# A change to a kernel

A Trainium2 kernel in Tile. Each change is traced through the code before it is run; then its result is given, and at the end why.

## The inputs

From the reference program:

~~~python
D_MODEL = 2048
BATCH = 1
SEQ = 256
DEPTH = 1
HEAD_DIM = 128
D_MIX = D_MODEL
POOL_WIDTH = D_MIX // 4
N_POOL_GROUPS = 4
POOL_GROUP_DIM = POOL_WIDTH // N_POOL_GROUPS
POOL_WINDOWS = (2, 4, 8, 16)
ATTN_WIDTH = D_MIX // 2
N_ATTN_HEADS = ATTN_WIDTH // HEAD_DIM
LRU_WIDTH = D_MIX - POOL_WIDTH - ATTN_WIDTH
N_LRU_BLOCKS = 4
LRU_BLOCK_DIM = LRU_WIDTH // N_LRU_BLOCKS
LRU_CONV_WIDTH = 4
LRU_C = 8.0
D_FF = ((8 * D_MODEL // 3 + 255) // 256) * 256
FFN_CONV_WIDTH = 3
Q_BLOCK = 128
N_IN = POOL_WIDTH + 3 * ATTN_WIDTH + N_ATTN_HEADS + 2 * LRU_WIDTH
EPS = 1e-6
DEPTH_2 = 2
CHUNK = 64
N_MEM = 256
N_BRANCH = 4
BRANCH_WIDTH = D_MODEL // 4
N_HEADS = BRANCH_WIDTH // HEAD_DIM
IDX_HEADS = 8
IDX_DIM = 64
TOPK_MAX = 256
ROPE_BASE = 10000.0
W = BRANCH_WIDTH
SPLIT_SIZES = (W, W, W, W, IDX_HEADS * IDX_DIM, IDX_DIM, IDX_HEADS,
               W, W, W, W,
               W, W, W, W,
               W, W,
               N_BRANCH * D_MODEL)
def setup_inputs(seed=0):
    out = dict(first_inputs(seed))
    for name, value in second_inputs(seed + 1).items():
        if name != "x":
            out[name + "_2"] = value
    return out
def setup_inputs(seed=0):
    import zlib
    import numpy as np
    out = dict(_drawn_inputs(seed))
    spreads = {}
    factors = {'lru_conv_b': 4.928,
     'lru_ba': 23.192,
     'lru_bi': 8.0,
     'ffn_conv_b': 7.256,
     'qk_norm_g_2': 8.0,
     'ret_norm_g_2': 5.935,
     'hgrn_norm_g_2': 5.833}
    for name, (base, spread) in spreads.items():
        noise = np.random.default_rng([zlib.crc32(name.encode()), seed]).standard_normal(out[name].shape)
        drawn = base * np.exp(spread * noise) if base else spread * noise
        out[name] = jnp.asarray(drawn.astype(out[name].dtype))
    for name, factor in factors.items():
        out[name] = (out[name] * factor).astype(out[name].dtype)
    return out
~~~

## The kernel

This version passes the check below. Parts that the changes do not touch are left out, as marked.

~~~python
import math
from contextlib import ExitStack
import numpy as np
import concourse.bass as bass
import concourse.tile as tile
from concourse import mybir
from concourse._compat import with_exitstack
F32 = mybir.dt.float32
F32R = mybir.dt.float32r
I32 = mybir.dt.int32
AF = mybir.ActivationFunctionType
ALU = mybir.AluOpType
AX = mybir.AxisListType
D = 2048
S = 256
EPS = 1e-6
NF = 44
HEADS = 4
QK = 128 ** -0.5
_COLS = [
    ("c", 16), ("g_mix", 16), ("g_ffn", 16), ("lam", 4), ("lcw", 16), ("lcb", 4), ("lba", 4), ("lbi", 4),
    ("psc", 4), ("fcw", 3 * NF), ("fcb", NF), ("bf", 8),
    ("ng", 32), ("qkg", 8), ("retg", 8), ("hgg", 8), ("lbl", 8), ("badac", 64),
]
_OFF = {}
_o = 0
for _n, _w in _COLS:
    _OFF[_n] = _o
    _o += _w
NCOLS = _o
CH_IN2 = ["cf", "cq", "ci", "cz", "aq", "ak", "av", "az", "qi", "bq", "bk", "bv", "bz", "mq", "mz"]
OFF_IN2 = {
    "aq": 0, "ak": 512, "av": 1024, "az": 1536, "qi": 2048, "bq": 2632, "bk": 3144, "bv": 3656, "bz": 4168,
    "cf": 4680, "ci": 5192, "cq": 5704, "cz": 6216, "mq": 6728, "mz": 7240,
}
NT4 = 30
NT2 = 5
LEVELS = [1, 2, 4, 8, 16, 32, 64]
@with_exitstack
def tile_body(ctx, tc, a, out, parts=("b1", "l0", "l1")):
    nc = tc.nc
    V, A, G, PE = nc.vector, nc.scalar, nc.gpsimd, nc.tensor
    const = ctx.enter_context(tc.tile_pool(name="const", bufs=1))
    big = ctx.enter_context(tc.tile_pool(name="big", bufs=NT4))
    raw_p = ctx.enter_context(tc.tile_pool(name="raw", bufs=3))
    wt_p = ctx.enter_context(tc.tile_pool(name="wt", bufs=3))
    t2_p = ctx.enter_context(tc.tile_pool(name="t2", bufs=NT2))
    sm_p = ctx.enter_context(tc.tile_pool(name="sm", bufs=24))
    ps_g = ctx.enter_context(tc.tile_pool(name="ps_g", bufs=4, space=bass.MemoryType.PSUM))
    ps_s = ctx.enter_context(tc.tile_pool(name="ps_s", bufs=4, space=bass.MemoryType.PSUM))
    def t4(shape, name, dt=F32):
        return big.tile([128] + list(shape), dt, tag="t4", name=name)
    def t2(shape, name, dt=F32):
        return t2_p.tile([128] + list(shape), dt, tag="t2", name=name)
    def sm(n, name):
        return sm_p.tile([128, n], F32, tag="sm", name=name)
    def pg(shape, name):
        return ps_g.tile([128] + list(shape), F32, tag="g", name=name)
    def pss(shape, name):
        return ps_s.tile([128] + list(shape), F32, tag="s", name=name)
    def mm(o, l, r, start, stop):
        PE.matmul(o, l, r, start=start, stop=stop, skip_group_check=True)
    cols = const.tile([128, NCOLS], F32, name="cols")
    kc = const.tile([128, 7 * 128], F32, name="kc")
    rope_c = const.tile([128, 2, 2, 128], F32, name="rope_c")
    nc.sync.dma_start(cols, a["cols"])
    nc.sync.dma_start(kc, a["kc"])
    def col(name, i=0, n=1):
        o = _OFF[name] + i
        return cols[:, o:o + n]
    ident = kc[:, 0:128]
    tri = kc[:, 128:256]
    ones = kc[:, 256:384]
    cmask = kc[:, 384:640]
    shift = kc[:, 640:896]
    half = const.tile([128, 8], F32, name="half")
    V.memset(half, -0.5)
    x = [const.tile([128, 2, 512], F32, name=f"x{i}") for i in range(4)]
    for i in range(4):
        nc.sync.dma_start(x[i], a["x"][i])
    nc.sync.dma_start(rope_c, a["rope"])
    P_DMA = 600
    P_SPLIT = 150
    def raw_load(src, shape):
        r = raw_p.tile([128] + list(shape), F32, tag="raw", name="raw")
        with tc.high_priority(offset=P_DMA):
            nc.sync.dma_start(r, src)
        return r
    def split(src, shape):
        h = wt_p.tile([128] + list(shape), F32R, tag="wh", name="wh")
        l = wt_p.tile([128] + list(shape), F32R, tag="wl", name="wl")
        with tc.high_priority(offset=P_SPLIT):
            A.activation(h, src, AF.Copy)
            V.tensor_tensor(l, src, h.bitcast(F32), ALU.subtract)
        return h, l
    def weights(src, nk):
        for g in range(0, nk, 4):
            r = raw_load(src[:, g:g + 4, :], [4, 512])
            for j in range(0, 4, 2):
                h, l = split(r[:, j:j + 2, :], [2, 512])
                for i in range(2):
                    yield g + j + i, h[:, i, :], l[:, i, :]
    def gemm_x(act, src, nk, name, step=None, w=512):
        ps = [pg([512], f"{name}{t}") for t in range(2)]
        for k, h, l in weights(src, nk):
            xh, xl = act(k)
            for t in range(2):
                ts = slice(t * 128, t * 128 + 128)
                mm(ps[t], xh[:, ts], h, k == 0, False)
                mm(ps[t], xh[:, ts], l, False, False)
                mm(ps[t], xl[:, ts], h, False, k == nk - 1)
            if step is not None and k % 4 == 3:
                step()
        return ps
    def gemm_w(act, src, nk, name, step=None):
        ps = [pg([2, 256], f"{name}{t}") for t in range(2)]
        for k, h, l in weights(src, nk):
            xh, xl = act(k)
            for b in range(4):
                o = ps[b // 2][:, b % 2, :]
                bs = slice(b * 128, b * 128 + 128)
                mm(o, h[:, bs], xh, k == 0 and b % 2 == 0, False)
                mm(o, l[:, bs], xh, False, False)
                mm(o, h[:, bs], xl, False, k == nk - 1)
            if step is not None and k % 4 == 3:
                step()
        return ps
    class Act:
        def __init__(self, n, name):
            self.hi = [None] * n
            self.lo = [None] * n
            self.name = name
        def alloc(self, i):
            if self.hi[i] is None:
                self.hi[i] = t4([4, 256], f"{self.name}h{i}", F32R)
                self.lo[i] = t4([4, 256], f"{self.name}l{i}", F32R)
        def __call__(self, k):
            return self.hi[k // 4][:, k % 4, :], self.lo[k // 4][:, k % 4, :]
        def parts(self, k, n):
            self.alloc(k // 4)
            s = slice(k % 4, k % 4 + n)
            return self.hi[k // 4][:, s, :], self.lo[k // 4][:, s, :]
    def act_from(dst, k, n, src, scale=None):
        h, l = dst.parts(k, n)
        if scale is None:
            A.activation(h, src, AF.Copy)
            V.tensor_tensor(l, src, h.bitcast(F32), ALU.subtract)
        else:
            A.activation(h, src, AF.Copy, scale=scale)
            V.scalar_tensor_tensor(l, src, scale, h.bitcast(F32), op0=ALU.mult, op1=ALU.subtract)
    def chunk_to_act(dst, c, xc, scale):
        for j in range(2):
            p = pss([2, 256], "tp")
            for i in range(2):
                f = (2 * j + i) * 128
                for t in range(2):
                    PE.transpose(p[:, i, t * 128:t * 128 + 128], xc[:, t, f:f + 128], ident)
            k = 4 * c + 2 * j
            s = scale(k)
            if isinstance(s, float):
                act_from(dst, k, 2, p, s)
            else:
                for i in range(2):
                    act_from(dst, k + i, 1, p[:, i:i + 1, :], scale(k + i))
    def rsqrt(dst, ss, n, mul, add):
        v = sm(n, "rsv")
        G.tensor_scalar(v, ss, mul, add, op0=ALU.mult, op1=ALU.add)
        G.tensor_tensor(dst, v, half[:, 0:n], ALU.pow)
    def sumsq_x(name):
        q = sm(8, name)
        for c in range(4):
            for t in range(2):
                z = t2([512], "sq")
                A.activation(z, x[c][:, t, :], AF.Square, accum_out=q[:, t * 4 + c:t * 4 + c + 1])
        r = sm(2, name + "r")
        V.tensor_reduce(r, q.rearrange("p (t c) -> p t c", t=2), axis=AX.X, op=ALU.add)
        return r
    def log1p_exp_neg_abs(dst, src, n):
        e = sm(n, "l1e")
        A.activation(e, src, AF.Abs)
        A.activation(e, e, AF.Exp, scale=-1.0)
        z = sm(n, "l1z")
        V.tensor_scalar(z, e, 2.0, None, op0=ALU.add)
        V.reciprocal(z, z)
        V.tensor_tensor(z, e, z, ALU.mult)
        q = sm(n, "l1q")
        V.tensor_tensor(q, z, z, ALU.mult)
        p = sm(n, "l1p")
        V.tensor_scalar(p, q, 1.0 / 17.0, None, op0=ALU.mult)
        for d in (15.0, 13.0, 11.0, 9.0, 7.0, 5.0, 3.0):
            V.scalar_tensor_tensor(p, p, 1.0 / d, q, op0=ALU.add, op1=ALU.mult)
        V.scalar_tensor_tensor(p, p, 1.0, z, op0=ALU.add, op1=ALU.mult)
        V.tensor_scalar(dst, p, 2.0, None, op0=ALU.mult)
    memkv = {}
    def spread(todo, groups):
        n, due = len(todo), [0.0]
        def step(rest=False):
            due[0] += n / groups
            while todo and (rest or due[0] >= 1.0):
                due[0] -= 1.0
                todo.pop(0)()
        return step
    def mem_layer(l, act, step=None, between=None):
        kp = gemm_x(act, a["w_mem"][l, 0], 16, "mk", step)
        mk = t4([2, 512], f"mk{l}")
        for t in range(2):
            A.activation(mk[:, t, :], kp[t], AF.Copy)
        kT = head_norm_T(mk, col("qkg", l * 4 + 3), f"mkT{l}")
        if between is not None:
            between()
        vp = gemm_x(act, a["w_mem"][l, 1], 16, "mv", step)
        mv = t4([2, 512], f"mv{l}")
        for t in range(2):
            A.activation(mv[:, t, :], vp[t], AF.Copy)
        memkv[l] = (kT, mv)
    def head_rstd(src, name, factor=1.0):
        ss = sm(8, name)
        for t in range(2):
            z = t2([512], "hsq")
            A.activation(z, src[t], AF.Square)
            V.tensor_reduce(ss[:, t * 4:t * 4 + 4], z.rearrange("p (h d) -> p h d", h=4), axis=AX.X, op=ALU.add)
        r = sm(8, name + "r")
        f2 = 1.0 / (factor * factor)
        rsqrt(r, ss, 8, f2 / 128.0, f2 * EPS)
        return r
    def bc_heads(r, t0, nt):
        return r[:, t0 * 4:(t0 + nt) * 4].unsqueeze(2).to_broadcast([128, nt * 4, 128])
    def heads_T(src, dst, g=None):
        for j in range(2):
            p = pss([2, 256], "hT")
            for i in range(2):
                h = 2 * j + i
                for t in range(2):
                    PE.transpose(p[:, i, t * 128:t * 128 + 128], src[:, t, h * 128:h * 128 + 128], ident)
            A.activation(dst[:, 2 * j:2 * j + 2, :], p, AF.Copy, scale=1.0 if g is None else g)
    def head_norm_T(src, g, name):
        r = head_rstd([src[:, t, :] for t in range(2)], name + "n")
        s8 = src.rearrange("p t (h d) -> p (t h) d", h=4)
        V.tensor_tensor(s8, s8, bc_heads(r, 0, 2), ALU.mult)
        dst = t4([4, 256], name)
        heads_T(src, dst, g)
        return dst
    def block1():
        cs = sm(16, "cs")
        A.activation(cs, col("c", 0, 16), AF.Tanh, scale=0.5)
        V.scalar_tensor_tensor(cs, cs, 1.0, col("c", 0, 16), op0=ALU.add, op1=ALU.mult)
        V.tensor_scalar(cs, cs, 0.5, None, op0=ALU.mult)
        csb = cs.unsqueeze(2).to_broadcast([128, 16, 128])
        accs = {}
        def ada_begin(s):
            accs[s] = [t4([1024], f"acc{s}_{i}") for i in range(2)]
        def ada_step(s, k):
            r = raw_load(a["w_ada"][k * 128:k * 128 + 128, s * D:s * D + D], [D])
            for i in range(2):
                w = r[:, i * 1024:i * 1024 + 1024]
                if k == 0:
                    V.tensor_scalar(accs[s][i], w, cs[:, 0:1], None, op0=ALU.mult)
                else:
                    V.scalar_tensor_tensor(accs[s][i], w, cs[:, k:k + 1], accs[s][i], op0=ALU.mult, op1=ALU.add)
        def ada_cols(s):
            o = sm(16, "adac")
            for b in range(0, 16, 4):
                p = pss([4, 128], "adap")
                for i in range(4):
                    f = (b + i) % 8 * 128
                    PE.transpose(p[:, i, :], accs[s][b // 8][:, f:f + 128], ident)
                V.tensor_reduce(o[:, b:b + 4], p, axis=AX.X, op=ALU.add)
            return o
        def bias_row(s, i):
            row = t2([512], "brow")
            o = (s == 5) * D + i * 512
            nc.scalar.dma_start(row, a["brows"][:, o:o + 512].to_broadcast([128, 512]))
            return row
        def ada_rows(s):
            t = [t4([2, 512], f"gt{s}_{i}") for i in range(2)]
            for i in range(4):
                p = pss([512], "adar")
                mm(p, ones, accs[s][i // 2][:, i % 2 * 512:i % 2 * 512 + 512], True, True)
                V.tensor_tensor(t[i // 2][:, i % 2, :], p, bias_row(s, i), ALU.add)
            return t
        gt1 = []
        gt1_p = [None]
        def gt1_step(n):
            i, g = divmod(n, 4)
            if n == 0:
                gt1.extend(t4([2, 512], f"gt2_{j}") for j in range(2))
            r = raw_load(a["w_gt1"][i][:, 4 * g:4 * g + 4, :], [4, 512])
            if g == 0:
                gt1_p[0] = pss([512], "gt1p")
            for k in range(4):
                mm(gt1_p[0], csb[:, 4 * g + k, :], r[:, k, :], g == 0 and k == 0, g == 3 and k == 3)
            if g == 3:
                V.tensor_tensor(gt1[i // 2][:, i % 2, :], gt1_p[0], bias_row(2, i), ALU.add)
        def mod_cols(g, s_sh, s_sc, name):
            order = (0, 1, 3, 4)
            gs = sm(16, name + "g")
            p = ada_cols(s_sc)
            V.scalar_tensor_tensor(gs, p, 1.0, col("badac", 16 * order.index(s_sc), 16), op0=ALU.add, op1=ALU.add)
            V.tensor_tensor(gs, gs, g, ALU.mult)
            sh = sm(16, name + "s")
            p = ada_cols(s_sh)
            V.tensor_tensor(sh, p, col("badac", 16 * order.index(s_sh), 16), ALU.add)
            return gs, sh
        mem = Act(4, "mem")
        for i in range(4):
            r = raw_load(a["memT"][:, 4 * i:4 * i + 4, :], [4, 256])
            act_from(mem, 4 * i, 4, r)
        ada_begin(1)
        ada_begin(0)
        step0 = spread([lambda s=s, k=k: ada_step(s, k) for k in range(16) for s in (1, 0)], 12)
        mem_layer(0, mem, step0)
        gsh = []
        def last_mem(step=None):
            if not gsh:
                step0(True)
                gsh.append(mod_cols(col("g_mix", 0, 16), 0, 1, "m1"))
        mem_layer(1, mem, step0, last_mem)
        del mem
        sp = sm(4, "sp")
        log1p_exp_neg_abs(sp, col("lam", 0, 4), 4)
        nl = sm(4, "nl")
        V.tensor_scalar(nl, col("lam", 0, 4), -1.0, 0.0, op0=ALU.mult, op1=ALU.max)
        V.tensor_tensor(sp, sp, nl, ALU.add)
        sp_a, sp_t = sm(4, "spa"), sm(4, "spt")
        V.tensor_scalar(sp_a, sp, -8.0, None, op0=ALU.mult)
        V.tensor_scalar(sp_t, sp, 8.0, None, op0=ALU.mult)
        nba, hbi = sm(4, "nba"), sm(4, "hbi")
        V.tensor_scalar(nba, col("lba", 0, 4), -1.0, None, op0=ALU.mult)
        V.tensor_scalar(hbi, col("lbi", 0, 4), 0.5, None, op0=ALU.mult)
        def modulated(gs, sh, name):
            ss = sumsq_x(name + "q")
            rs = sm(2, name + "r")
            rsqrt(rs, ss, 2, 1.0 / D, EPS)
            h = Act(4, name)
            for c in range(4):
                xn = t4([2, 512], "xn")
                for t in range(2):
                    A.activation(xn[:, t, :], x[c][:, t, :], AF.Copy, scale=rs[:, t:t + 1])
                for j in range(2):
                    p = pss([2, 256], "tp")
                    for i in range(2):
                        f = (2 * j + i) * 128
                        for t in range(2):
                            PE.transpose(p[:, i, t * 128:t * 128 + 128], xn[:, t, f:f + 128], ident)
                    k = 4 * c + 2 * j
                    tmp = t2([2, 256], "hm")
                    for i in range(2):
                        A.activation(tmp[:, i, :], p[:, i, :], AF.Identity, scale=gs[:, k + i:k + i + 1], bias=sh[:, k + i:k + i + 1])
                    act_from(h, k, 2, tmp)
            return h
        h = modulated(*gsh[0], "h1")
        ada_begin(4)
        ada_begin(3)
        step_gt1 = spread([lambda n=n: gt1_step(n) for n in range(16)], 34)
        step_mod = spread([lambda s=s, k=k: ada_step(s, k) for k in range(16) for s in (4, 3)], 48)
        def step1():
            step_gt1()
            step_mod()
        y = Act(4, "y")
        lx = t4([4, 256], "lx")
        p = gemm_w(h, a["win1"][0], 16, "lx", step1)
        for j in range(2):
            A.activation(lx[:, 2 * j:2 * j + 2, :], p[j], AF.Copy)
        xc = t4([4, 256], "xc")
        for b in range(4):
            A.activation(xc[:, b, :], lx[:, b, :], AF.Identity, scale=col("lcw", 12 + b), bias=col("lcb", b))
            for n in (1, 2, 3):
                V.scalar_tensor_tensor(xc[:, b, n:], lx[:, b, 0:256 - n], col("lcw", 4 * (3 - n) + b), xc[:, b, n:],
                                       op0=ALU.mult, op1=ALU.add)
        lw = t4([8, 128], "lw")
        nc.scalar.dma_start(lw, a["lruw"])
        gr = t4([4, 256], "gr")
        gi = t4([4, 256], "gi")
        for w, (dst, bias, f, s) in enumerate(((gr, nba, AF.Exp, -1.0), (gi, hbi, AF.Tanh, 0.5))):
            for j in range(2):
                p = pss([2, 256], "lg")
                for i in range(2):
                    b = 2 * j + i
                    mm(p[:, i, :], lw[:, w * 4 + b, :], xc[:, b, :], True, True)
                for i in range(2):
                    b = 2 * j + i
                    A.activation(dst[:, b, :], p[:, i, :], f, scale=s, bias=bias[:, b:b + 1])
        V.tensor_scalar(gr, gr, 1.0, None, op0=ALU.add)
        V.reciprocal(gr, gr)
        la = t4([4, 256], "la")
        lt = t4([4, 256], "lt")
        for b in range(4):
            A.activation(la[:, b, :], gr[:, b, :], AF.Exp, scale=sp_a[:, b:b + 1])
            A.activation(lt[:, b, :], gr[:, b, :], AF.Tanh, scale=sp_t[:, b:b + 1])
        u = gr
        V.tensor_tensor(u, la, la, ALU.mult)
        V.scalar_tensor_tensor(u, u, 1.0, lt, op0=ALU.add, op1=ALU.mult)
        A.activation(u, u, AF.Sqrt, scale=0.25)
        V.scalar_tensor_tensor(gi, gi, 1.0, xc, op0=ALU.add, op1=ALU.mult)
        V.tensor_tensor(u, u, gi, ALU.mult)
        hs = gi
        for b in range(4):
            V.tensor_tensor_scan(hs[:, b, :], la[:, b, :], u[:, b, :], 0.0, op0=ALU.mult, op1=ALU.add)
        p = gemm_w(h, a["win1"][1], 16, "ly", step1)
        ly = lx
        yq = lt
        for j in range(2):
            A.activation(ly[:, 2 * j:2 * j + 2, :], p[j], AF.Copy)
        A.activation(yq, ly, AF.Square)
        V.tensor_scalar(yq, yq, 0.044715, 1.0, op0=ALU.mult, op1=ALU.add)
        V.tensor_tensor(yq, yq, ly, ALU.mult)
        A.activation(yq, yq, AF.Tanh, scale=math.sqrt(2.0 / math.pi))
        V.scalar_tensor_tensor(yq, yq, 1.0, ly, op0=ALU.add, op1=ALU.mult)
        V.tensor_tensor(yq, yq, hs, ALU.mult)
        act_from(y, 12, 4, yq, 0.5)
        qT = [t4([4, 256], f"qT{i}") for i in range(2)]
        kT = [t4([4, 256], f"kT{i}") for i in range(2)]
        for i in range(2):
            p = gemm_w(h, a["win1"][2 + i], 16, "q", step1)
            for j in range(2):
                A.activation(qT[i][:, 2 * j:2 * j + 2, :], p[j], AF.Copy, scale=QK)
        for i in range(2):
            p = gemm_w(h, a["win1"][4 + i], 16, "k", step1)
            for j in range(2):
                A.activation(kT[i][:, 2 * j:2 * j + 2, :], p[j], AF.Copy)
        zf = forget_logits(h)
        lf = sm(16, "lf")
        fx = sm(16, "fx")
        V.tensor_tensor(fx.rearrange("p (t h) -> p t h", t=2), zf[:, :, 0:8],
                        col("bf", 0, 8).unsqueeze(1).to_broadcast([128, 2, 8]), ALU.add)
        log1p_exp_neg_abs(lf, fx, 16)
        V.scalar_tensor_tensor(lf, fx, 0.0, lf, op0=ALU.min, op1=ALU.subtract)
        p = pss([16], "F")
        mm(p[:, 0:8], tri, lf[:, 0:8], True, True)
        mm(p[:, 8:16], ones, lf[:, 0:8], True, False)
        mm(p[:, 8:16], tri, lf[:, 8:16], False, True)
        Fc = sm(16, "Fc")
        V.tensor_copy(Fc, p)
        p = pss([256], "FT")
        for t in range(2):
            PE.transpose(p[0:8, t * 128:t * 128 + 128], Fc[:, t * 8:t * 8 + 8], ident)
        nFT = t2([256], "nFT")
        G.memset(nFT, 0.0)
        A.activation(nFT[0:8, :], p[0:8, :], AF.Copy, scale=-1.0)
        sel = t4([8, 128], "sel")
        nc.scalar.dma_start(sel, a["sel"])
        p = gemm_w(h, a["win1"][6], 16, "pool", step1)
        up = t4([4, 256], "up")
        for j in range(2):
            A.activation(up[:, 2 * j:2 * j + 2, :], p[j], AF.Copy)
        pw = t4([8, 128], "pw")
        nc.scalar.dma_start(pw[:, 0:4, :], a["poolw"])
        rc = t4([4, 256], "rc")
        nc.scalar.dma_start(rc, a["poolrc"])
        pa = t4([4, 256], "pa")
        pb = t4([4, 256], "pb")
        src, dst = up, pa
        for g in range(4):
            n = 1 << g
            V.tensor_copy(dst[:, g:, 0:n], src[:, g:, 0:n])
            V.tensor_tensor(dst[:, g:, n:], src[:, g:, n:], src[:, g:, 0:256 - n], ALU.add)
            V.tensor_tensor(rc[:, g, :], rc[:, g, :], dst[:, g, :], ALU.mult)
            src, dst = dst, (pb if dst is pa else pa)
        V.tensor_tensor(rc, rc, up, ALU.subtract)
        for j in range(2):
            p = pss([2, 256], "py")
            for i in range(2):
                g = 2 * j + i
                mm(p[:, i, :], pw[:, g, :], rc[:, g, :], True, True)
            for i in range(2):
                act_from(y, 2 * j + i, 1, p[:, i:i + 1, :], col("psc", 2 * j + i))
        v = [t4([2, 512], f"v{i}") for i in range(2)]
        def values(i):
            p = gemm_x(h, a["win1"][7 + i], 16, "v", step1)
            for t in range(2):
                A.activation(v[i][:, t, :], p[t], AF.Copy)
        PT = {}
        def scores(hd):
            i, j = divmod(hd, 4)
            q_, k_ = qT[i][:, j, :], kT[i][:, j, :]
            p = pss([384], "sc")
            mm(p[:, 0:128], q_[:, 0:128], k_[:, 0:128], True, False)
            mm(p[:, 0:128], sel[:, hd, :], nFT[:, 0:128], False, True)
            mm(p[:, 128:384], q_[:, 128:256], k_, True, False)
            mm(p[:, 128:384], sel[:, hd, :], nFT, False, True)
            s_ = t2([384], "fs")
            V.scalar_tensor_tensor(s_[:, 0:128], p[:, 0:128], Fc[:, hd:hd + 1], cmask[:, 128:256], op0=ALU.add, op1=ALU.add)
            V.scalar_tensor_tensor(s_[:, 128:384], p[:, 128:384], Fc[:, 8 + hd:9 + hd], cmask, op0=ALU.add, op1=ALU.add)
            m_ = sm(4, "fm")
            V.tensor_reduce(m_[:, 0:1], s_[:, 0:128], axis=AX.X, op=ALU.max, negate=True)
            V.tensor_reduce(m_[:, 1:2], s_[:, 128:384], axis=AX.X, op=ALU.max, negate=True)
            A.activation(s_[:, 0:128], s_[:, 0:128], AF.Exp, bias=m_[:, 0:1], accum_out=m_[:, 2:3])
            A.activation(s_[:, 128:384], s_[:, 128:384], AF.Exp, bias=m_[:, 1:2], accum_out=m_[:, 3:4])
            V.reciprocal(m_[:, 2:4], m_[:, 2:4])
            G.tensor_scalar(s_[:, 0:128], s_[:, 0:128], m_[:, 2:3], None, op0=ALU.mult)
            G.tensor_scalar(s_[:, 128:384], s_[:, 128:384], m_[:, 3:4], None, op0=ALU.mult)
            p = pss([384], "pt")
            PE.transpose(p[:, 0:128], s_[:, 0:128], ident)
            PE.transpose(p[:, 128:256], s_[:, 128:256], ident)
            PE.transpose(p[:, 256:384], s_[:, 256:384], ident)
            t_ = t2([384], "PT")
            A.activation(t_, p, AF.Copy)
            PT[hd] = t_
        def pv(hp):
            p = pss([2, 256], "pv")
            for i in range(2):
                hd = 2 * hp + i
                vi, vj = divmod(hd, 4)
                vv = v[vi][:, :, vj * 128:vj * 128 + 128]
                mm(p[:, i, :], vv[:, 0, :], PT[hd][:, 0:256], True, False)
                mm(p[:, i, 128:256], vv[:, 1, :], PT[hd][:, 256:384], False, True)
            act_from(y, 4 + 2 * hp, 2, p)
        for i in range(2):
            values(i)
            for hp in range(2):
                for j in range(2):
                    scores(4 * i + 2 * hp + j)
                pv(2 * i + hp)
        step_gt1(True)
        del h
        gt = gt1
        for c in range(4):
            p = gemm_x(y, a["wo1"][c], 16, "wo", step_mod)
            for t in range(2):
                z = t2([512], "wz")
                V.tensor_tensor(z, p[t], gt[c // 2][:, c % 2, :], ALU.mult)
                V.tensor_tensor(x[c][:, t, :], x[c][:, t, :], z, ALU.add)
        step_mod(True)
        h = modulated(*mod_cols(col("g_ffn", 0, 16), 3, 4, "m2"), "h2")
        ada_begin(5)
        step2 = spread([lambda k=k: ada_step(5, k) for k in range(16)], 46)
        halves = [range(0, 12), range(12, 22)]
        for hf, pairs in enumerate(halves):
            gT = Act(6, f"gT{hf}")
            for n, c in enumerate(pairs):
                p = gemm_w(h, a["wgu"][c], 16, "gu", step2)
                ga = t2([2, 256], "ga")
                gt_ = t2([2, 256], "gt_")
                for i in range(2):
                    j = 2 * c + i
                    g_ = p[i][:, 0, :]
                    A.activation(ga[:, i, :], g_, AF.Identity, scale=col("fcw", 2 * NF + j), bias=col("fcb", j))
                    V.scalar_tensor_tensor(ga[:, i, 1:], g_[:, 0:255], col("fcw", NF + j), ga[:, i, 1:], op0=ALU.mult, op1=ALU.add)
                    V.scalar_tensor_tensor(ga[:, i, 2:], g_[:, 0:254], col("fcw", j), ga[:, i, 2:], op0=ALU.mult, op1=ALU.add)
                A.activation(gt_, ga, AF.Tanh, scale=0.5)
                V.scalar_tensor_tensor(ga, gt_, 1.0, ga, op0=ALU.add, op1=ALU.mult)
                for i in range(2):
                    V.tensor_tensor(ga[:, i, :], ga[:, i, :], p[i][:, 1, :], ALU.mult)
                act_from(gT, 2 * n, 2, ga, 0.5)
            nk = 2 * len(pairs)
            if hf == 0:
                step2(True)
                gt2 = ada_rows(5)
            for c in range(4):
                p = gemm_x(gT, a["wdn"][c][:, 24 * hf:24 * hf + nk, :], nk, "dn")
                for t in range(2):
                    z = t2([512], "wz")
                    V.tensor_tensor(z, p[t], gt2[c // 2][:, c % 2, :], ALU.mult)
                    V.tensor_tensor(x[c][:, t, :], x[c][:, t, :], z, ALU.add)
    def forget_logits(act):
        r = sm_p.tile([128, 128], F32, tag="swr", name="swr", bufs=1)
        nc.scalar.dma_start(r, a["wf1"])
        wh = sm_p.tile([128, 128], F32R, tag="swh", name="swh", bufs=1)
        wl = sm_p.tile([128, 128], F32R, tag="swl", name="swl", bufs=1)
# ... lines 560 to 562 left out
        for k in range(16):
# ... lines 564 to 567 left out
            mm(p[0:8, :], wh[:, ks], xl, False, k == 15)
        z = t2([256], "zfs")
        G.memset(z, 0.0)
        A.activation(z[0:8, :], p[0:8, :], AF.Copy)
# ... lines 572 to 575 left out
    lbA = const.tile([128, 8], F32, name="lbA")
    lbB = const.tile([128, 8], F32, name="lbB")
# ... lines 578 to 595 left out
    def layer_entry(l, first):
        h = Act(4, f"h{l}x")
        rr = const.tile([128, 2], F32, name=f"rr{l}")
        rh = const.tile([128, 2], F32, name=f"rh{l}")
        if first:
# ... lines 601 to 605 left out
            for c in range(4):
                for t in range(2):
                    z = t2([512], "sq")
                    A.activation(z, x[c][:, t, :], AF.Square, accum_out=q1[:, t * 4 + c:t * 4 + c + 1])
                    V.tensor_tensor(x[c][:, t, :], x[c][:, t, :], fg[c // 2][:, c % 2, :], ALU.mult)
                    z = t2([512], "sq")
                    A.activation(z, x[c][:, t, :], AF.Square, accum_out=q2[:, t * 4 + c:t * 4 + c + 1])
                chunk_to_act(h, c, x[c], lambda k: col("ng", l * 16 + k))
            s1, s2, r1 = sm(2, "s1"), sm(2, "s2"), sm(2, "r1")
            V.tensor_reduce(s1, q1.rearrange("p (t c) -> p t c", t=2), axis=AX.X, op=ALU.add)
# ... lines 616 to 621 left out
            for c in range(4):
                for t in range(2):
                    V.tensor_scalar(x[c][:, t, :], x[c][:, t, :], r1[:, t:t + 1], None, op0=ALU.mult)
        else:
            q1 = sm(8, "q1")
            for c in range(4):
                for t in range(2):
                    z = t2([512], "sq")
                    A.activation(z, x[c][:, t, :], AF.Square, accum_out=q1[:, t * 4 + c:t * 4 + c + 1])
                chunk_to_act(h, c, x[c], lambda k: col("ng", l * 16 + k))
            s1 = sm(2, "s1")
            V.tensor_reduce(s1, q1.rearrange("p (t c) -> p t c", t=2), axis=AX.X, op=ALU.add)
            rsqrt(rr, s1, 2, 1.0 / D, EPS)
        V.tensor_scalar(rh, rr, 0.5, None, op0=ALU.mult)
        return h, rr, rh
    def layer(l, h, rr, rh):
        rb = t2([2, 128], "rb")
        for t in range(2):
            V.tensor_copy(rb[:, t, :], rr[:, t:t + 1].to_broadcast([128, 128]))
# ... lines 641 to 643 left out
        rrow = sm_p.tile([128, 256], F32, tag="rrow", name="rrow", bufs=1)
        A.activation(rrow, p, AF.Copy)
        rrow2 = rrow.unsqueeze(1).to_broadcast([128, 2, 256])
        def src(name):
            return a["win2"][l, CH_IN2.index(name)]
        def in_x(name):
            p = gemm_x(h, src(name), 16, name)
            o = t4([2, 512], f"{name}{l}")
            for t in range(2):
                A.activation(o[:, t, :], p[t], AF.Copy, scale=rr[:, t:t + 1])
            return o
        def in_silu(name):
            p = gemm_x(h, src(name), 16, name)
            o = t4([2, 512], f"{name}{l}")
            for t in range(2):
                z = t2([512], "zt")
                A.activation(z, p[t], AF.Tanh, scale=rh[:, t:t + 1])
                A.activation(o[:, t, :], p[t], AF.Copy, scale=rr[:, t:t + 1])
                V.scalar_tensor_tensor(o[:, t, :], z, 1.0, o[:, t, :], op0=ALU.add, op1=ALU.mult)
            return o
        def in_w(name):
            p = gemm_w(h, src(name), 16, name)
            o = t4([4, 256], f"{name}{l}")
            for j in range(2):
                V.tensor_tensor(o[:, 2 * j:2 * j + 2, :], p[j], rrow2, ALU.mult)
            return o
        def to_branch(br, g=None):
            b = Act(1, f"br{l}")
            for j in range(2):
# ... lines 673 to 677 left out
                if g is None:
                    act_from(b, 2 * j, 2, p)
                else:
                    for i in range(2):
                        act_from(b, 2 * j + i, 1, p[:, i:i + 1, :], g(2 * j + i))
            return b
        def normed_branch(o, sz, g):
            r = head_rstd(o, f"nb{l}", factor=0.5)
            br = t4([2, 512], f"nbr{l}")
            for t in range(2):
                V.tensor_tensor(br[:, t, :], o[t], sz[:, t, :], ALU.mult)
            b8 = br.rearrange("p t (h d) -> p (t h) d", h=4)
            V.tensor_tensor(b8, b8, bc_heads(r, 0, 2), ALU.mult)
            return to_branch(br, g)
        def softmax_pv(scores, v, sz, nk):
            br = t4([2, 512], f"sbr{l}")
            for t in range(2):
# ... lines 695 to 697 left out
                for j in range(2):
                    s_ = scores(t, j)
                    V.tensor_reduce(su[:, 2 * j:2 * j + 2], s_, axis=AX.X, op=ALU.max, negate=True)
                    e = t2([2, n * 128], "ex")
                    for i in range(2):
                        hd = 2 * j + i
# ... lines 704 to 720 left out
        def mix_c():
# ... lines 722 to 733 left out
            AT = t4([2, 4, 128], "AT")
# ... lines 735 to 741 left out
            for n, b in enumerate(LEVELS):
                V.tensor_tensor(qt, q, f, ALU.mult)
                if b == 1:
                    kk_ = kin
                else:
                    V.tensor_tensor(kt, kin, Gs, ALU.mult)
                    kk_ = kt
# ... lines 749 to 762 left out
            for hd in range(4):
                mm(p[:, hd, :], kt[:, hd, 0:128], qt[:, hd, 128:256], True, True)
            Ax = t2([4, 128], "AX")
            A.activation(Ax, p, AF.Copy)
            ci = in_x("ci")
            sz = in_silu("cz")
            o = [pss([512], "co") for _ in range(2)]
            for t in range(2):
                for hd in range(4):
                    hs_ = slice(hd * 128, hd * 128 + 128)
                    mm(o[t][:, hs_], AT[:, t, hd, :], ci[:, t, hs_], True, t == 0)
                    if t == 1:
                        mm(o[t][:, hs_], Ax[:, hd, :], ci[:, 0, hs_], False, True)
            return normed_branch(o, sz, lambda hd: col("hgg", l * 4 + hd))
        def mix_a():
            kp = pss([256], "ki")
            for g in range(2):
                r = raw_load(a["wki2"][l][:, g * 8:g * 8 + 8, :], [8, 128])
                for j in range(2):
                    wh, wl = split(r[:, 4 * j:4 * j + 4, :], [4, 128])
                    for i in range(4):
# ... lines 784 to 787 left out
                        mm(kp, wh[:, i, :], xl, False, k == 15)
            kw = t2([256], "kw")
            V.tensor_tensor(kw, kp, rrow, ALU.mult)
            p = pss([2, 128], "wiT")
# ... lines 792 to 796 left out
            for i in range(2):
                mm(p[:, i, :], shift[:, i * 128:i * 128 + 128], kw, True, True)
            ki = t2([2, 256], "ki")
            A.activation(ki, p, AF.Copy)
            qi = in_w("qi")
            score = [t2([256], f"score{t}") for t in range(2)]
            for t in range(2):
                n = 128 * (t + 1)
                for j in range(2):
                    for b in range(2):
                        p = pss([2, n], "ix")
                        for i in range(2):
                            mm(p[:, i, :], qi[:, 2 * j + b, t * 128:t * 128 + 128], ki[:, i, 0:n], True, True)
                        z = t2([2, n], "ixr")
                        A.activation(z, p, AF.Relu, scale=0.125)
                        for i in range(2):
                            hd = 4 * j + 2 * b + i
                            w_ = ws[:, t * 8 + hd:t * 8 + hd + 1]
                            if hd == 0:
                                V.tensor_scalar(score[t][:, 0:n], z[:, i, :], w_, None, op0=ALU.mult)
                            else:
                                V.scalar_tensor_tensor(score[t][:, 0:n], z[:, i, :], w_, score[t][:, 0:n], op0=ALU.mult, op1=ALU.add)
                V.memset(score[t][0:64, n - 64:n], -3.0e38)
# ... lines 820 to 832 left out
            def scores(t, j):
                n = 128 * (t + 1)
                p = pss([2, n], "as")
                for i in range(2):
                    mm(p[:, i, :], qT[:, 2 * j + i, t * 128:t * 128 + 128], kT[:, 2 * j + i, 0:n], True, True)
                s_ = t2([2, n], "asm")
                V.tensor_tensor(s_, p, score[t][:, 0:n].unsqueeze(1).to_broadcast([128, 2, n]), ALU.add)
                return s_
            return softmax_pv(scores, av, sz, lambda t: t + 1)
        def mix_b():
            def roped(name, kn):
# ... lines 844 to 859 left out
            dec0 = t4([4, 256], "dec0")
            dec1 = t2([4, 128], "dec1")
            nc.scalar.dma_start(dec0, a["dec0"])
            nc.scalar.dma_start(dec1, a["dec1"])
# ... lines 864 to 877 left out
            for t in range(2):
                for hd in range(4):
                    hs_ = slice(hd * 128, hd * 128 + 128)
                    mm(o[t][:, hs_], s0[:, hd, t * 128:t * 128 + 128], bv[:, 0, hs_], True, t == 0)
                    if t == 1:
                        mm(o[t][:, hs_], s1[:, hd, :], bv[:, 1, hs_], False, True)
            return normed_branch(o, sz, lambda hd: col("retg", l * 4 + hd))
        def mix_m():
            kT, mv = memkv[l]
# ... lines 887 to 891 left out
            def scores(t, j):
                p = pss([2, 256], "ms")
                for i in range(2):
                    mm(p[:, i, :], qT[:, 2 * j + i, t * 128:t * 128 + 128], kT[:, 2 * j + i, :], True, True)
                return p
            return softmax_pv(scores, mv, sz, lambda t: 2)
        merged = [None] * 4
        def gates(n, c):
            p = gemm_x(h, a["wgate2"][l, n, c], 16, "gate")
            sg = t4([2, 512], f"sg{l}")
            for t in range(2):
                A.activation(sg[:, t, :], p[t], AF.Tanh, scale=rh[:, t:t + 1])
            return sg
        def prod(n, c, sg, br, first):
            p = gemm_x(br, a["wbr2"][l, n, c], 4, "prod")
            if first:
                merged[c] = t4([2, 512], f"mg{l}")
            for t in range(2):
                if first:
                    V.scalar_tensor_tensor(merged[c][:, t, :], sg[:, t, :], 1.0, p[t], op0=ALU.add, op1=ALU.mult)
                else:
                    z = t2([512], "pz")
                    V.scalar_tensor_tensor(z, sg[:, t, :], 1.0, p[t], op0=ALU.add, op1=ALU.mult)
                    G.tensor_tensor(merged[c][:, t, :], merged[c][:, t, :], z, ALU.add)
        mixes = [(2, mix_c), (0, mix_a), (1, mix_b), (3, mix_m)]
        br = mixes[0][1]()
        for m, (n, _) in enumerate(mixes):
            nxt = mixes[m + 1][1]() if m + 1 < 4 else None
            sgs = [gates(n, c) for c in range(4)]
            for c in range(4):
# ... lines 922 to 924 left out
        for c in range(4):
            chunk_to_act(mT, c, merged[c], lambda k: 0.5)
        for c in range(4):
            p = gemm_x(mT, a["wo2"][l, c], 16, "wo2")
            for t in range(2):
                V.tensor_tensor(x[c][:, t, :], x[c][:, t, :], p[t], ALU.add)
    if "b1" in parts:
        block1()
    else:
        mem = Act(4, "mem")
        for i in range(4):
# ... lines 936 to 943 left out
    for l in range(2):
        if f"l{l}" in parts:
            h, rr, rh = layer_entry(l, l == 0 and "nofg" not in parts)
            layer(l, h, rr, rh)
    for c in range(4):
        nc.sync.dma_start(out.rearrange("o (t p) d -> p (o t) d", p=128)[:, :, c * 512:c * 512 + 512], x[c])
def _pack(w, n=512):
    k, m = w.shape
    return np.ascontiguousarray(w.reshape(k // 128, 128, m // n, n).transpose(2, 1, 0, 3))
def _colmat(v):
    return v.reshape(-1, 128).T
def prepare(i):
# ... lines 956 to 973 left out
    a["kc"] = np.concatenate([
        (s == t).astype(f32), (s <= t).astype(f32), np.ones((128, 128), f32),
        np.zeros((128, 128), f32), np.where(t <= s, 0.0, -1e30).astype(f32),
        ((s == t) & (s < 64)).astype(f32), (s + 64 == t).astype(f32),
# ... lines 978 to 1022 left out
def kernel(**inputs):
# ... lines 1024 to 1029 left out
    for name, v in prepare(inputs).items():
        arrays[f"in_{name}_dram"] = v
        args[name] = nc.dram_tensor(f"in_{name}_dram", v.shape, _mybir.dt.from_np(v.dtype), kind="ExternalInput").ap()
    out = nc.dram_tensor("out_0_dram", (1, S, D), F32, kind="ExternalOutput").ap()
# ... lines 1034 to 1038 left out
~~~

## The check

Each version is built for the chip and then run in the instruction-level simulator with its race detector on. The run must end, and the outputs must be finite and agree with the reference within bounds. A version can fail by a data race, a semaphore race, a deadlock, NaN or inf, wrong values, a read of memory that it has not written, or a refusal by the build. The simulator fills memory that was never written with NaN and refuses most reads of bytes that still belong to an earlier tile. Tile gives a tile its slot at its first write; tiles of one tag take their slots in the order in which the code first writes them, while other ready work may be reordered; a deadlock over slots is found when the kernel is built.

## Change 1, to the kernel above

~~~diff
--- before.py
+++ after.py
@@ -33,8 +33,14 @@
     "aq": 0, "ak": 512, "av": 1024, "az": 1536, "qi": 2048, "bq": 2632, "bk": 3144, "bv": 3656, "bz": 4168,
     "cf": 4680, "ci": 5192, "cq": 5704, "cz": 6216, "mq": 6728, "mz": 7240,
 }
-NT4 = 30
+NT4 = 26
 NT2 = 5
+NRAW = 3
+NWT = 5
+GT1_PE = (0,)
+P_DMA = 600
+P_SPLIT = 150
+FILL = (34, 48)
 LEVELS = [1, 2, 4, 8, 16, 32, 64]
 @with_exitstack
 def tile_body(ctx, tc, a, out, parts=("b1", "l0", "l1")):
@@ -42,8 +48,8 @@
     V, A, G, PE = nc.vector, nc.scalar, nc.gpsimd, nc.tensor
     const = ctx.enter_context(tc.tile_pool(name="const", bufs=1))
     big = ctx.enter_context(tc.tile_pool(name="big", bufs=NT4))
-    raw_p = ctx.enter_context(tc.tile_pool(name="raw", bufs=3))
-    wt_p = ctx.enter_context(tc.tile_pool(name="wt", bufs=3))
+    raw_p = ctx.enter_context(tc.tile_pool(name="raw", bufs=NRAW))
+    wt_p = ctx.enter_context(tc.tile_pool(name="wt", bufs=NWT))
     t2_p = ctx.enter_context(tc.tile_pool(name="t2", bufs=NT2))
     sm_p = ctx.enter_context(tc.tile_pool(name="sm", bufs=24))
     ps_g = ctx.enter_context(tc.tile_pool(name="ps_g", bufs=4, space=bass.MemoryType.PSUM))
@@ -79,8 +85,6 @@
     for i in range(4):
         nc.sync.dma_start(x[i], a["x"][i])
     nc.sync.dma_start(rope_c, a["rope"])
-    P_DMA = 600
-    P_SPLIT = 150
     def raw_load(src, shape):
         r = raw_p.tile([128] + list(shape), F32, tag="raw", name="raw")
         with tc.high_priority(offset=P_DMA):
@@ -279,18 +283,29 @@
                 V.tensor_tensor(t[i // 2][:, i % 2, :], p, bias_row(s, i), ALU.add)
             return t
         gt1 = []
-        gt1_p = [None]
+        gt1_a = [None, None]
         def gt1_step(n):
             i, g = divmod(n, 4)
             if n == 0:
                 gt1.extend(t4([2, 512], f"gt2_{j}") for j in range(2))
             r = raw_load(a["w_gt1"][i][:, 4 * g:4 * g + 4, :], [4, 512])
+            on_pe = i in GT1_PE
             if g == 0:
-                gt1_p[0] = pss([512], "gt1p")
+                gt1_a[0] = pss([512], "gt1p") if on_pe else t2([512], "gt1a")
             for k in range(4):
-                mm(gt1_p[0], csb[:, 4 * g + k, :], r[:, k, :], g == 0 and k == 0, g == 3 and k == 3)
+                kk = 4 * g + k
+                if on_pe:
+                    mm(gt1_a[0], csb[:, kk, :], r[:, k, :], kk == 0, kk == 15)
+                elif kk == 0:
+                    V.tensor_scalar(gt1_a[0], r[:, k, :], cs[:, 0:1], None, op0=ALU.mult)
+                else:
+                    V.scalar_tensor_tensor(gt1_a[0], r[:, k, :], cs[:, kk:kk + 1], gt1_a[0], op0=ALU.mult, op1=ALU.add)
             if g == 3:
-                V.tensor_tensor(gt1[i // 2][:, i % 2, :], gt1_p[0], bias_row(2, i), ALU.add)
+                p = gt1_a[0]
+                if not on_pe:
+                    p = pss([512], "gt1p")
+                    mm(p, ones, gt1_a[0], True, True)
+                V.tensor_tensor(gt1[i // 2][:, i % 2, :], p, bias_row(2, i), ALU.add)
         def mod_cols(g, s_sh, s_sc, name):
             order = (0, 1, 3, 4)
             gs = sm(16, name + "g")
@@ -351,8 +366,8 @@
         h = modulated(*gsh[0], "h1")
         ada_begin(4)
         ada_begin(3)
-        step_gt1 = spread([lambda n=n: gt1_step(n) for n in range(16)], 34)
-        step_mod = spread([lambda s=s, k=k: ada_step(s, k) for k in range(16) for s in (4, 3)], 48)
+        step_gt1 = spread([lambda n=n: gt1_step(n) for n in range(16)], FILL[0])
+        step_mod = spread([lambda s=s, k=k: ada_step(s, k) for k in range(16) for s in (4, 3)], FILL[1])
         def step1():
             step_gt1()
             step_mod()
~~~

### Trace

1. The diff, hunk by hunk.
 - `NT4 = 30` becomes 26: pool `big`, tag `t4`, loses four slots. `NRAW = 3` leaves `raw` unchanged. `NWT = 5` gives tags `wh` and `wl` five slots each instead of three. `P_DMA`, `P_SPLIT`, `FILL` and `GT1_PE` become module names.
 - `raw_p` and `wt_p` take the new names.
 - The local `P_DMA` and `P_SPLIT` are removed.
 - `gt1_step`: column block i = 0 stays on the tensor engine; i = 1, 2, 3 accumulate on VectorE in a `t2` tile `gt1a`, then one `mm(p, ones, gt1_a[0], True, True)` goes into a `pss` tile.
 - The `spread` counts 34 and 48 become `FILL[0]` and `FILL[1]`, with the same values.

2. Names. `raw_load` and `split` read the module-level `P_DMA = 600` and `P_SPLIT = 150`, the same numbers as before. `FILL` and `GT1_PE` are defined before any call. Nothing is read undefined.

3. SBUF space. A `t4` slot is 4 x 256 x 4 = 4096 bytes per partition, so four fewer release 16384. A `wh` or `wl` tile of [2, 512] is 4096 bytes; two more slots on each of two tags take 16384. The sum is unchanged, so a refusal for space has no ground here.

4. Arithmetic of the new path. Does VectorE accumulation give the same rows? At kk = 0 `V.tensor_scalar(gt1_a[0], r[:, k, :], cs[:, 0:1], ...)` writes the whole tile; kk = 1..15 add `r * cs[:, kk]`. Each partition p then holds the sum over kk of cs[p, kk] * w. The product with `ones` sums over p and puts the sum on every output row, which is what `csb[:, kk, :]` did over 16 matmuls. One [512] fp32 output is 2048 bytes, one bank, with start and stop both set. VectorE reads SBUF there and PSUM only once in the final add. Values and operands hold.

5. Does `gt1a`, held over four steps, exhaust `t2` (5 slots)? `step1` runs 4 times in each of nine gemms: lx 1-4, ly 5-8, q 9-16, k 17-24, pool 25-28, v 29-36. Item n is popped at call ceil((n+1) x 2.125): n = 4 at 11, n = 7 at 17 or, with rounding, 18, n = 8 at 20, n = 11 at 26, n = 12 at 28, n = 15 at 34 or, with rounding, 35. So the i = 3 accumulator lives from the pool gemm into `values(1)`, across `scores(0..3)`. At the write of `PT1` the live tiles are nFT, gt1a, PT0, PT1: four, fs1 having ended with its transposes. At fs2 they are nFT, gt1a, PT0, PT1, fs2: five. `PT2` can take the slot of fs2, and fs3 waits for `pv(0)`, which needs nothing later of that tag. The `brow` at n = 15 comes after fs3 and PT3, and `pv(0)` frees slots. It fits. What `forget_logits` holds there is partly left out.

6. Does 26 suffice for `t4`? Slots go out in code order of first writes, so the live count is needed at each point. LRU part, at `lt`: memkv 4 (kT and mv of both layers, read in `mix_m`), h 8, accs[4] and accs[3] 4 (first written in the lx gemm), plus lx, xc, lw, gr, gi, la, lt = 7. That is 23, which fits. gt1 tile 0 is first written at n = 3, call 9, after the LRU tiles are finished apart from y's own.

7. After ly: `act_from(y, 12, 4, yq, 0.5)` writes y.hi[3] and y.lo[3], 2 tiles that live to `gemm_x(y, a["wo1"][c], ...)`. lx, lt and gi are then finished.

8. At the pool section, tiles written earlier and read later:
 - memkv: 4, read in the layers.
 - h: `Act(4)` hi and lo, 8, read in `values(i)`.
 - accs[4], accs[3]: 4. `step_mod` has 32 items over 48 calls and only 36 calls fall in these gemms; the rest run in the wo1 gemms, and `ada_cols` reads them after.
 - y index 3: 2.
 - qT 2 and kT 2, read in `scores`.
 - sel: 1, `sel = t4([8, 128], "sel")`, read in `scores`.
 - gt1 tiles: 2. `gt1[0]` is written at n = 3; `gt1[1]` at n = 11 (i = 2, g = 3), call 26, inside the pool gemm. Both are read in the wo1 loop.
 The sum is 4+8+4+2+2+2+1+2 = 25.

9. Then the pool section itself writes up (26), pw (27), rc (28), pa (29), pb (30). Can any of them start after another ends? `up` is read last by `V.tensor_tensor(rc, rc, up, ALU.subtract)`, after the g loop. `pw` is read by `mm(p[:, i, :], pw[:, g, :], rc[:, g, :], ...)`, later still. `rc` is updated for every g. In trip g = 1, src is pa and dst is pb, so pb is first written while pa is read. All five overlap: the need is 30, exactly the old constant.

10. With 26 slots, `up` takes the last one. The first write of `pw` is the DMA `nc.scalar.dma_start(pw[:, 0:4, :], a["poolw"])`, and it waits for a release. Can reordered work release one of the 25, or `up`?
 - `up` ends only after the subtraction into rc, which needs rc, pa and pb, all behind pw in tag order.
 - h ends after `values(1)`, whose outputs v[0] and v[1] are `t4` tiles behind pb.
 - qT[1], kT[1] and sel end after `scores(7)`, qT[0] and kT[0] after `scores(3)`. The scores take `t2` slots for PT, which `pv` releases, and `pv` needs v and y tiles of the blocked tag.
 - accs, gt1 and y index 3 end in or after the wo1 gemms, which need all of y, y[0] being written from rc.
 - memkv ends in the layers, behind everything.
 Every release depends on a tile still queued behind pw.

11. The change does not lower the need here: the new `gt1a` is a `t2` tile and both `gt1` tiles remain. The later layers, partly left out, need no count, as block 1 comes first.

12. Weighing. Space, values, operands and `t2` hold on the printed lines. The `t4` shortage is certain on any schedule: 30 tiles are live at once in block 1 against 26 slots, with `pw` waiting for a release that itself waits for `pw`. The build should report a deadlock over slots before any run.

Verdict before the run: it deadlocks (chance of passing: 3 in 100).

### Result

The version passed the check.

## Why change 1 passed

A near version deadlocked:

~~~text
DeadlockException: Deadlock detected!
Tile gt2_1_1267 (needed by I-2948, InstTensorTensor from kernel.py::308) is waiting for a slot of tag 't4' of pool 'big' (bufs=24); all of that tag's slots are held by acc3_0_1083, acc3_1_1084, acc4_0_1081, acc4_1_1082, gt2_0_1266, h1h0_992, h1h1_1017, h1h2_1042, h1h3_1067, h1l0_993, h1l1_1018, h1l2_1043, h1l3_1068, kT0_1673, kT1_1674, mkT0_322, mkT1_713, mv0_517, mv1_923, qT0_1671, qT1_1672, sel_2814, yh3_1667, yl3_1668.
Tile v0_3388 (needed by I-3396, InstMatmult from kernel.py::68) is waiting for a slot of tag 'g' of pool 'ps_g' (bufs=4); all of that tag's slots are held by pool0_2816, pool1_2817, v0_3120, v1_3121.
[cut]
~~~

From that version to this one:

~~~diff
--- before.py
+++ after.py
@@ -34,8 +34,8 @@
     "cf": 4680, "ci": 5192, "cq": 5704, "cz": 6216, "mq": 6728, "mz": 7240,
 }
-NT4 = 24
+NT4 = 26
 NT2 = 5
 NRAW = 3
-NWT = 6
+NWT = 5
 GT1_PE = (0,)
 P_DMA = 600
~~~

The place where the near version stuck is the pool section of `block1`. Just before `up`, 25 `t4` tiles are live: the 24 holders in the near version's message plus `gt1[1]`. With `NT4 = 26`, `gt2_1` gets the 25th slot and `up` the 26th. Writing `up` with `A.activation(up[:, 2 * j:2 * j + 2, :], p[j], AF.Copy)` ends `pool0` and `pool1`, which frees two of the four `ps_g` slots. `values(1)` can then run its matmuls into PSUM, beside the finished `values(0)`, without any `v` tile in SBUF. Those are the last reads of `h`, so its eight slots return, and `pw`, `rc`, `pa` and `pb` fit.

The near run shows the chain cut. With 24 slots `gt2_1` waits, so `up`, later in the same tag, cannot be written; `v0_3388` then waits for tag `g`, held by `pool0`, `pool1`, `v0_3120` and `v1_3121`, and `h` stays. By the same count 25 would also fail (not run).

The deciding rule is the stated one: a slot is taken at first write, in code order per tag, while other ready work may move ahead. The four PSUM buffers come from `bufs=4`. NWT 6 to 5 pays for the two slots: 2 x 4096 bytes.

On a chip. No chip run of this version is shown, and a pass in the simulator leaves that open.

The trace in hindsight. Step 10 went wrong: "h ends after `values(1)`, whose outputs v[0] and v[1] are `t4` tiles behind pb." It assumed that reading `h` to the end requires the `v` tiles. `gemm_x` reads `h` only in `mm(ps[t], ...)`, and its outputs are `pg` tiles; the copy into `v[i]` is a separate instruction and may wait. Counting `ps_g` slots (four: two for each `values` call, once `up` has drained `pool0` and `pool1`) would have shown that `h` ends without `pw`.

Steps 8 and 9 count correctly, 25 and then five overlapping tiles, but the sum of 30 is in code order; step 12's "certain on any schedule" falls, since eight of the 25 can end before `pw` starts. The 25 agrees with the message's 24 holders plus the waiting `gt2_1`. No second fault was named.

To carry over. When a change cuts a pool's slots, do not add up lifetimes in code order alone: for each live tile find its last reading instruction, and check whether that reader can run ahead, here into free PSUM buffers, before the blocked tile is written.
